# A change to a kernel

A Trainium2 kernel in raw Bass. Each change is traced through the code before it is run; then its result is given, and at the end why.

## The inputs

From the reference program:

~~~python
D_MODEL = 1024
BATCH = 1
SEQ = 256
DEPTH = 2
N_BRANCH = 4
A_HEADS = 4
A_HEAD_DIM = 128
A_WIDTH = A_HEADS * A_HEAD_DIM
IDX_HEADS = 4
IDX_DIM = 64
TOPK_MAX = 256
CB_WIDTH = 512
CB_CONV = 31
CC_WIDTH = 512
CC_CONV = 3
SB_HEADS = 4
SB_HEAD_DIM = 128
SB_WIDTH = SB_HEADS * SB_HEAD_DIM
D_FF = 2816
FFN_CONV = 3
ROPE_THETA = 500000.0
ROT_FRACTION_DIV = 4
BLOCK_Q = 128
NORM_EPS = 1e-6
SPLIT_SIZES = (A_WIDTH, A_WIDTH, A_WIDTH, IDX_HEADS * IDX_DIM, IDX_DIM, IDX_HEADS,
               2 * CB_WIDTH, 3 * CC_WIDTH, 3 * SB_WIDTH, N_BRANCH * D_MODEL)
N_IN = sum(SPLIT_SIZES)
RMS_EPS = 1e-6
Q_BLOCK = 128
MLA_HEADS = 4
MLA_NOPE = 64
MLA_ROPE = 32
MLA_V = 64
MLA_Q_LORA = 256
MLA_KV_LORA = 128
MLA_WIDTH = MLA_HEADS * MLA_V
ROPE_THETA_2 = 10000.0
GDN_HEADS = 4
GDN_DK = 128
GDN_DV = 128
GDN_CONV = 4
GDN_CHUNK = 64
GDN_WIDTH = GDN_HEADS * GDN_DV
MOBA_HEADS = 4
MOBA_DH = 64
MOBA_BLOCK = 256
MOBA_TOPK = 3
MOBA_WIDTH = MOBA_HEADS * MOBA_DH
T5_BUCKETS = 32
def setup_inputs(seed=0):
    out = dict(first_inputs(seed))
    for name, value in second_inputs(seed + 1).items():
        if name != "x":
            out[name + "_2"] = value
    return out
def setup_inputs(seed=0):
    import zlib
    import numpy as np
    out = dict(_drawn_inputs(seed))
    spreads = {}
    factors = {'g_qa': 6.894,
     'g_ka': 6.419,
     'cb_ln_b': 5.441,
     'norm_w_2': 8.0,
     'mla_q_norm_2': 8.0,
     'mla_w_uq_2': 2.901,
     'mla_kv_norm_2': 8.0,
     'gdn_norm_w_2': 8.0,
     't5_table_2': 4.911,
     'final_norm_w_2': 2.782}
    for name, (base, spread) in spreads.items():
        noise = np.random.default_rng([zlib.crc32(name.encode()), seed]).standard_normal(out[name].shape)
        drawn = base * np.exp(spread * noise) if base else spread * noise
        out[name] = __import__('jax').numpy.asarray(drawn.astype(out[name].dtype))
    for name, factor in factors.items():
        out[name] = (out[name] * factor).astype(out[name].dtype)
    return out
~~~

## The kernel

This version passes the check below. Parts that the changes do not touch are left out, as marked.

~~~python
from contextlib import ExitStack
import numpy as np
import concourse.bass as bass
from concourse import mybir
F32 = mybir.dt.float32
I32 = mybir.dt.int32
ALU = mybir.AluOpType
ACT = mybir.ActivationFunctionType
AX = mybir.AxisListType
P = 128
S = 256
D = 1024
L = 2
FF = 2816
NIN1 = 10052
NIN2 = 3752
SLOT = 4 * 512
NSLOT = 3
PART = 2 * 512
NPART = 4
F32R = mybir.dt.float32r
NEG = -1e30
PICKED = -3e38
PL = {}
# ... lines 25 to 30 left out
NPL = _at
ROWS = {"g_q": (0, 128), "g_k": (128, 128), "g_ki": (256, 64)}
CN = {}
# ... lines 34 to 40 left out
NCN = _at
# ... lines 42 to 44 left out
    def __init__(self, sem):
        self.sem, self.n, self.ops, self.seen = sem, 0, [], {}
    def wait(self, *tokens):
        for t in tokens:
            if t is None:
                continue
            if isinstance(t, list):
                self.wait(*t)
            elif self.seen.get(id(t[0]), 0) < t[1]:
                self.seen[id(t[0])] = t[1]
                self.ops.append(lambda e, t=t: e.wait_ge(t[0], t[1]))
    def quiet(self, fn):
        self.ops.append(fn)
    def __call__(self, fn, *after):
        self.wait(*after)
        self.n += 1
        self.ops.append(lambda e: fn(e).then_inc(self.sem, 1))
        return (self.sem, self.n)
    def run(self, e):
        for op in self.ops:
            op(e)
def build(nc, a, out):
    ctx = ExitStack()
    with ctx:
        def sb(name, shape, dt=F32):
            return ctx.enter_context(nc.sbuf_tensor(name, shape, dt))
        def sem(name):
            return ctx.enter_context(nc.semaphore(name))
        banks = [ctx.enter_context(nc.psum_tensor(f"bank{i}", [P, 512], F32)) for i in range(8)]
# ... lines 74 to 93 left out
        fhi = first.enter_context(nc.sbuf_tensor("fhi", [P, 2, 4, S], F32R))
        flo = first.enter_context(nc.sbuf_tensor("flo", [P, 2, 4, S], F32R))
        w1 = first.enter_context(nc.sbuf_tensor("w1", [P, 18568], F32))
        first.close()
        w2 = sb("w2", [P, 24064])
        def part1(o, n):
            assert o + n <= 18568
            return w1[:, o:o + n]
        def c4(ap):
            return ap.rearrange("p (c s) -> p c s", s=S)
# ... lines 104 to 120 left out
        def part2(o, n):
            return w2[:, o:o + n]
# ... lines 123 to 133 left out
        pe, ve, ac, po = (Queue(sem(n)) for n in ("s_pe", "s_dve", "s_act", "s_pool"))
# ... lines 135 to 139 left out
        def con(name, a0=0, a1=None):
            o, w = CN[name]
            return cst[:, o + a0:o + (w if a1 is None else a1)]
        def prm(name, layer, a0=0, a1=None):
            o, w = PL[name]
            o += layer * NPL
            return par[:, o + a0:o + (w if a1 is None else a1)]
        def row(name, layer):
            o, w = ROWS[name]
            return gains[:, layer * 320 + o:layer * 320 + o + w]
        def dma(q, dst, src, s, *after):
            q.wait(*after)
            q.quiet(lambda e: e.dma_start(dst, src).then_inc(s, 16))
        ident = con("ident")
        loads, parts = [], []
        def load(src, cuts):
            k, n = src.shape[1], src.shape[2]
            assert k * n <= SLOT
            for c in cuts:
                parts.append((len(loads),) + c)
            loads.append((src, k, n))
        def load_k8(w, c0, c1):
            for k in (0, 4):
                load(w[:, k:k + 4, c0:c1], [(0, 2, 0, c1 - c0), (2, 4, 0, c1 - c0)])
# ... lines 164 to 181 left out
                def down(i):
                    for k in range(4 * i, min(4 * i + 4, 22), 2):
                        load(w[:, k:k + 2, :], [(0, 2, 0, 512), (0, 2, 512, 1024)])
# ... lines 185 to 208 left out
        def issue(i, *after):
            if i < len(loads):
                src, k, n = loads[i]
                dma(sp, ring[:, i % NSLOT, 0:k * n].rearrange("p (k n) -> p k n", k=k), src,
                    s_slot[i % NSLOT], *after)
# ... lines 214 to 226 left out
        def take():
            j = used[0]
            used[0] += 1
            while cutq[0] <= min(j + NPART - 1, len(parts) - 1) and cutq[0] - NPART < j:
                split_part(cutq[0])
                cutq[0] += 1
            return (j,) + landed.pop(j)
        def done(j, th, tl):
            hi_done[j], lo_done[j] = th, tl
            while cutq[0] <= min(j + NPART, len(parts) - 1):
                split_part(cutq[0])
                cutq[0] += 1
        free = [None] * 8
        turn = {"m": 0, "s": 0}
        def bank(kind):
            b = turn[kind] % 4 + (4 if kind == "s" else 0)
            turn[kind] += 1
            return b, banks[b], free[b]
        def group(o, pairs, *after, start=True, stop=True, tr=False):
            pe.wait(*after)
            tok = None
            for i, (l_, r_) in enumerate(pairs):
                last = i == len(pairs) - 1
                f = (lambda e, l_=l_, r_=r_, i=i, last=last:
                     e.matmul(o, l_, r_, start=start and i == 0, stop=stop and last))
                if last:
                    tok = pe(f)
                else:
                    pe.quiet(f)
            return tok
        def turnover(o, i_, *after):
            k = i_.shape[0]
            return pe(lambda e: e.transpose(o, i_, ident[0:k, 0:k]), *after)
        def vtt(o, i0, i1, op, *after, q=None):
            return (q or ve)(lambda e: e.tensor_tensor(o, i0, i1, op), *after)
        def vts(o, i0, s1, s2, o1, o2, *after, q=None):
            if s2 is None:
                return (q or ve)(lambda e: e.tensor_scalar(o, i0, s1, None, o1), *after)
            return (q or ve)(lambda e: e.tensor_scalar(o, i0, s1, s2, o1, o2), *after)
        def vst(o, i0, s_, i1, o1, o2, *after, q=None):
            return (q or ve)(lambda e: e.scalar_tensor_tensor(out=o, in0=i0, scalar=s_, in1=i1, op0=o1, op1=o2), *after)
        def vcp(o, i_, *after, q=None):
            return (q or ve)(lambda e: e.tensor_copy(o, i_), *after)
        def act(o, i_, f, *after, **kw):
            return ac(lambda e: e.activation(o, i_, f, **kw), *after)
        def half(n):
            return mhalf[:, :].to_broadcast([P, n])
        def bc(ap, shape, ax=1):
            return ap.unsqueeze(ax).to_broadcast(shape)
        def split(h_, l_, src, *after):
            th = act(h_, src, ACT.Copy, *after)
            return [th, vtt(l_, src, h_, ALU.subtract, th)]
        def streamed(nparts, src, t_src, chans=None, toks=None, held=None, k0=0, first_=True, final=True,
                     on=None):
            sh, sl = src
            nb = 2 if toks else (chans + 1) // 2
            if held is None:
                held = [bank("m") for _ in range(nb)]
            for q_ in range(nparts):
                j, wh, wl, th, tl = take()
                kn = wh.shape[1]
                if q_ == 0:
                    pe.wait([h_[2] for h_ in held])
                pe.wait([t_src[c] for c in range(k0 // 2, (k0 + kn + 1) // 2)] if isinstance(t_src, Pairs)
                        else t_src)
                ends = []
                for half_, tok in ((0, th), (1, tl)):
                    pe.wait(tok)
                    w_ = (wh, wl)[half_]
                    todo = []
                    for u in range(2 if toks else chans):
                        for k in range(kn):
                            for s_ in ((sh, sl) if half_ == 0 else (sh,)):
                                if toks:
                                    o = held[u][1][:, 0:toks]
                                    pr = (s_[:, k0 + k, u * P:u * P + P], w_[:, k, 0:toks])
                                    opens = k == 0 and s_ is sh
                                else:
                                    o = held[u // 2][1][:, (u % 2) * S:(u % 2) * S + S]
                                    pr = (w_[:, k, u * P:u * P + P], s_[:, k0 + k, :])
                                    opens = k == 0 and s_ is sh and u % 2 == 0
                                todo.append((o, pr, first_ and q_ == 0 and half_ == 0 and opens,
                                             final and q_ == nparts - 1 and half_ == 1))
                    for n_, (o, pr, st_, sp_) in enumerate(todo):
                        f = (lambda e, o=o, pr=pr, st_=st_, sp_=sp_:
                             e.matmul(o, pr[0], pr[1], start=st_, stop=sp_, skip_group_check=True))
                        if n_ == len(todo) - 1:
                            ends.append(pe(f))
                        else:
                            pe.quiet(f)
                done(j, ends[0], ends[1])
                k0 += kn
                if on:
                    on()
            return held, ends[1]
        assert CN["ident"] == (0, 128)
        dma(sp, x[:, :, :], a["x"][0].rearrange("(t p) d -> p t d", p=P), s_x)
# ... lines 324 to 333 left out
        GAIN = (s_gn, 16)
        CST, PAR, XIN, IDN = (s_c, 16), (s_p, 16), (s_x, 16), (s_id, 16)
# ... lines 336 to 338 left out
        z2 = ve(lambda e: e.memset(ccp[:, :, 0:2], 0.0))
        def normed_T(layer, gname, t_x):
            ts = []
            for tb, nh in ((0, 0), (1, 0), (0, 1), (1, 1)):
                cols = slice(512 * nh, 512 * nh + 512)
                q_ = 2 * tb + nh
                ts.append(act(xn[:, tb, cols], x[:, tb, cols], ACT.Square, t_x[q_], scale=1.0 / 32,
                              accum_out=st[:, q_:q_ + 1]))
            t = vst(st[:, 4:6], st[:, 0:4:2], 1e-6, st[:, 1:4:2], ALU.add, ALU.add, ts)
# ... lines 348 to 370 left out
        def rope(v, nh, half, cos, sin, tmp, t):
            x1, x2 = v[:, :, 0:half], v[:, :, half:2 * half]
            c, s_ = bc(cos, [P, nh, half]), bc(sin, [P, nh, half])
            ts = [vtt(tmp[:, 0], x1, c, ALU.mult, t), vtt(tmp[:, 1], x2, s_, ALU.mult, t),
                  vtt(tmp[:, 2], x2, c, ALU.mult, t), vtt(tmp[:, 3], x1, s_, ALU.mult, t)]
            vtt(x1, tmp[:, 0], tmp[:, 1], ALU.subtract, ts)
            return vtt(x2, tmp[:, 2], tmp[:, 3], ALU.add, ts)
# ... lines 378 to 423 left out
                t = outp(tb, bk, lambda h, kb: (V(h, kb), pt[tb][kb][:, h, :]), tb + 1,
                         [tp[tb], t_v, fr])
                war_pt[tb] = t[0]
                free[b] = t[1]
            yield
        beside = []
        def tick(sides):
            ahead, rest = sides
            for g in list(beside):
                try:
                    next(g)
                except StopIteration:
                    beside.remove(g)
            again = 1 if ahead else 2
            if ahead:
                try:
                    next(ahead[0])
                except StopIteration:
                    ahead.pop(0)
            for _ in range(again):
                if rest:
                    g = rest.pop(0)
                    try:
                        next(g)
                        rest.append(g)
                    except StopIteration:
                        pass
        def drain(sides):
            while sides[0] or sides[1] or beside:
                tick(sides)
        def tables(res):
            t = vcp(posf[:, :], posi[:, :], (s_pos, 16))
# ... lines 456 to 459 left out
            MAGIC = 12582912.0
            TWO = [6.28125, 0.0019350051879882812, 3.019916050561733e-07, 2.0561020951390433e-14]
# ... lines 462 to 489 left out
        def block1(l, t_x):
            t_h = normed_T(l, "g_mix", t_x)
            res = {}
            sides = ([], [])
            hh = (hhi, hlo)
            qk = [A1.rearrange("p (h d) -> p h d", h=8), B1.rearrange("p (h d) -> p h d", h=8)]
            vA = vAf.rearrange("p (t n) -> p t n", t=2)
# ... lines 497 to 501 left out
            F = [(fhi[:, r], flo[:, r]) for r in range(2)]
            def go():
                tick(sides)
            if l == 0:
                sides[0].append(tables(at_start))
            held, t = streamed(4, hh, t_h, chans=4, on=go)
            for p_, (b, bk, _) in enumerate(held):
                tsg = act(sgb[:, 2 * p_:2 * p_ + 2].rearrange("p c s -> p (c s)"), bk[:, :], ACT.Sigmoid, t,
                          res.get("sgb"))
                free[b] = tsg
            held, t = streamed(4, hh, t_h, chans=4, on=go)
            tg = []
            for p_, (b, bk, _) in enumerate(held):
# ... lines 515 to 522 left out
                def add_tap(j, t):
                    last[3] = vtt(cacc[:, 3], cacc[:, 3], tap[:, j % 2], ALU.add, t, last[3], q=po)
                    taps[j % 2] = last[3]
# ... lines 526 to 688 left out
                def outp(tb, bk, pr, nkb, aft):
                    for h in range(4):
                        t = group(bk[:, h * P:h * P + P], [pr(h, kb) for kb in range(nkb)], aft)
                    e_ = split(F[1][0][:, :, tb * P:tb * P + P], F[1][1][:, :, tb * P:tb * P + P],
                               bk[:, :].rearrange("p (h k) -> p h k", h=4), t, res["wo_c"])
                    res["ya", tb] = e_
                    return t, e_
# ... lines 696 to 795 left out
            def short_branch():
                for j in range(3):
                    for c in range(4):
                        wv = prm("cc_w", l, c * 3 + j, c * 3 + j + 1)
                        if j == 0:
                            t = vts(yc[:, c], ccp[:, c, 0:S], wv, None, ALU.mult, None, tc_, PAR, z2)
                        else:
                            t = vst(yc[:, c], ccp[:, c, j:j + S], wv, yc[:, c], ALU.mult, ALU.add, t)
                    yield
                t = vtt(yc, yc, gbS, ALU.mult, t, tb_)
                res["yc"] = split(F[1][0], F[1][1], yc, t)
                yield
            sides[1].append(short_branch())
            mprev = [None] * 4
            for n_b, (bi, key, r) in enumerate(((1, "yb", 0), (2, "yc", 1), (3, "yd", 0), (0, "ya", 1))):
                for hf in range(2):
# ... lines 812 to 828 left out
                    for p_, (b, bk, _) in enumerate(held):
# ... lines 830 to 833 left out
                        if n_b == 0:
                            while ("mask", 1) not in res:
                                tick(sides)
                            mprev[q_] = free[b] = res["sgb"] = vtt(m2, b3, g2, ALU.mult, t, tsg, res["mask", 1])
                        else:
                            free[b] = vtt(g2, b3, g2, ALU.mult, t, tsg)
                            mprev[q_] = res["sgb"] = vtt(m2, m2, g2, ALU.add, free[b], mprev[q_],
                                                         q=ve if n_b == 3 else po)
                        if n_b == 3 and hf == 1:
                            mprev[q_] = split(hhi[:, 2 * q_:2 * q_ + 2], hlo[:, 2 * q_:2 * q_ + 2], m2,
                                              mprev[q_], t_gate)
                res["wo_" + "abcd"[bi]] = t
            drain(sides)
            t_x = row_out((hhi, hlo), mprev, t_x)
            t_h = normed_T(l, "g_ffn", t_x)
            z3 = ve(lambda e: e.memset(gpad[:, :, :, 0:2], 0.0), t_x)
            acc = [bank("s") for _ in range(4)]
            fre = [None, None]
# ... lines 852 to 856 left out
            def down(i6, kn, tf):
                t_nh = [None, None]
                for k in range(0, kn, 2):
                    for nh in range(2):
                        _, t_nh[nh] = streamed(1, F[i6 % 2], tf, toks=512, held=[acc[nh], acc[2 + nh]], k0=k,
                                         first_=i6 == 0 and k == 0, final=i6 == 5 and k == kn - 2)
                        if i6 == 5 and k == kn - 2:
                            add_half(acc, nh, t_nh[nh], t_xo)
                fre[i6 % 2] = t_nh[1]
                return t_nh
            for i6 in range(6):
                n = 4 if i6 < 5 else 2
                held, t = streamed(4, hh, t_h, chans=n)
                ty = [None] * 4
                for p_, (b, bk, _) in enumerate(held):
# ... lines 872 to 883 left out
                    lastg[p_] = ty[2 * p_ + 1]
                held, t = streamed(4, hh, t_h, chans=n)
                t1 = act(sg[:, 0:n], y[:, 0:n], ACT.Sigmoid, ty[0:n])
                t1 = vtt(y[:, 0:n], y[:, 0:n], sg[:, 0:n], ALU.mult, t1)
# ... lines 888 to 899 left out
            return t_xo
        def add_half(acc, nh, t, t_xo):
            for tb in range(2):
                b, bk = acc[2 * tb + nh][0:2]
                xs = x[:, tb, nh * 512:nh * 512 + 512]
                free[b] = t_xo[2 * tb + nh] = vtt(xs, bk[:, :], xs, ALU.add, t)
        def row_out(src, t_src, t_x, order=(0, 1, 2, 3), before=None, on=None):
            acc = [bank("m") for _ in range(4)]
            t_xo = [None] * 4
            for n, c in enumerate(order):
                if before:
                    before(c)
                calm[0] = n > 1
                for nh in range(2):
                    _, t = streamed(1, src, t_src[c], toks=512, held=[acc[nh], acc[2 + nh]], k0=2 * c,
                                    first_=n == 0, final=n == 3, on=on)
                    if n == 3:
                        add_half(acc, nh, t, t_xo)
            calm[0] = False
            return t_xo
        def bias_tiles():
            yield
            for h in range(4):
                b, bk, fr = bank("s")
                t = group(bk[:, 0:S], [(bufB[:, 0:128], bufA[:, h * S:(h + 1) * S])], (s_bi, 64), (s_fl, 16), fr)
                t = vcp(bia[:, h, :], bk[:, 0:S], t)
                free[b] = t
                t_bias[0] = vtt(bia[:, h, 128:256], bia[:, h, 128:256], con("causal"), ALU.add, t)
                yield
        t_bias = [None]
        def block2(l, t_x):
            z4 = ve(lambda e: e.memset(gdp[:, :, :, 0:3], 0.0), t_x)
            dma(ac, wuq[:, :, :], a["mla_w_uq_2"][l].rearrange("(k p) n -> p k n", p=P), s_u, t_x)
            dma(ac, wukv[:, :], a["mla_w_ukv_2"][l], s_u)
            t_wu = (s_u, 32 * (l + 1))
            t_h = normed_T(l, "norm2", t_x)
            res = {}
            sides = ([], [])
            if l == 0:
                for h in range(4):
                    dma(ac, bufA[:, h * S:(h + 1) * S], a["toep"][h], s_bi, (s_sc, 16), t_x)
                dma(ac, bufB[:, 0:128], a["flip"], s_fl)
                sides[1].append(bias_tiles())
            yT = mer
            m0 = xn[:, :, 0:416]
            mtmp = xn[:, :, 416:1024]
            hh = (hhi, hlo)
            def go():
                tick(sides)
            qm = [bufA[:, 0:384].rearrange("p (h d) -> p h d", h=4), bufB[:, 0:384].rearrange("p (h d) -> p h d", h=4)]
            km = [bufA[:, 384:768].rearrange("p (h d) -> p h d", h=4), bufB[:, 384:768].rearrange("p (h d) -> p h d", h=4)]
            vm = [bufA[:, 768:1024], bufB[:, 768:1024]]
            lgs = [bufC[:, :], bufD[:, :]]
            cqT = bufE[:, 0:512].rearrange("p (k s) -> p k s", k=2)
            ckT = bufE[:, 512:768]
            qmT = bufF[:, :].rearrange("p (h s) -> p h s", s=S)
# ... lines 956 to 1021 left out
                def mask(tb, hp):
                    return bc(mk0 if tb == 0 else mk1, [P, 2, P * (tb + 1)])
# ... lines 1024 to 1032 left out
                def mqT(h, tb):
                    return cq[64 * (h % 2):64 * (h % 2) + 64, h // 2, tb * P:tb * P + P]
                def mkT(h, k0, k1):
                    return ck[64 * (h % 2):64 * (h % 2) + 64, h // 2, k0:k1]
                def mask2(tb, hp):
                    return bia[:, hp:hp + 3:2, 128:256] if tb == 0 else bia[:, hp:hp + 3:2, :]
# ... lines 1039 to 1044 left out
            def pair_out(name, c0, gname):
                def outp(tb, bk, pr, nkb, aft):
                    for h in range(4):
                        o = bk[64 * (h % 2):64 * (h % 2) + 64, (h // 2) * P:(h // 2) * P + P]
                        t = group(o, [pr(h, kb) for kb in range(nkb)], aft)
                    e_ = act(yT[:, c0:c0 + 2, tb * P:tb * P + P],
                             bk[:, 0:2 * P].rearrange("p (h k) -> p h k", h=2), ACT.Copy, t)
                    res[name, tb] = e_
                    return t, e_
                return outp
# ... lines 1055 to 1060 left out
            def cell(n):
                o = nst[0]
                nst[0] += n
                return st[:, o:o + n]
# ... lines 1065 to 1081 left out
            def decay_prep(t_rows):
                b, bk, fr = bank("s")
                for tb in range(2):
                    t = turnover(bk[:, 8 * tb:8 * tb + 8], rows8[:, tb * P:tb * P + P], t_rows, fr)
                free[b] = tbg = vcp(bg, bk[:, 0:16].rearrange("p (t n) -> p t n", t=2), t)
                t = act(beta, bg[:, :, 0:4], ACT.Sigmoid, tbg)
                ta = vtt(t4a, bg[:, :, 4:8], bc(prm("dtb", l), [P, 2, 4]), ALU.add, tbg)
                t1 = act(t4b, t4a, ACT.Abs, ta)
                t1 = act(t4b, t4b, ACT.Exp, t1, scale=-1.0)
                t1 = act(t4b, t4b, ACT.Ln, t1, bias=1.0)
                t2 = act(ea, prm("alog", l), ACT.Exp)
                t1 = vst(t4a, t4a, 0.0, t4b, ALU.max, ALU.add, t1, t2)
                t1 = vst(gv, t4a, -1.0, bc(ea, [P, 2, 4]), ALU.mult, ALU.mult, t1, t)
                for _ in range(3):
                    yield
                b, bk, fr = bank("s")
                for tb in range(2):
                    t = group(bk[:, 16 * tb:16 * tb + 4], [(con("tri"), gv[:, tb])], t1, fr)
                    t = group(bk[:, 16 * tb + 4:16 * tb + 8], [(con("blk"), gv[:, tb])])
                    t = group(bk[:, 16 * tb + 8:16 * tb + 12], [(con("half0"), gv[:, tb])])
                    t = group(bk[:, 16 * tb + 12:16 * tb + 16], [(con("half1"), gv[:, tb])])
                v = bk[:, 0:32].rearrange("p (t n) -> p t n", t=2)
                t2 = vcp(gc, v[:, :, 0:4], t)
                t3 = vts(ngc, v[:, :, 0:4], -1.0, None, ALU.mult, None, t)
                t4 = vtt(edl, v[:, :, 4:8], gc, ALU.subtract, t2)
                t5 = act(gend.rearrange("p t c h -> p t (c h)"), v[:, :, 8:16], ACT.Exp, t3, t4)
                t6 = act(egc, gc, ACT.Exp, t2)
                t7 = act(edl, edl, ACT.Exp, t4)
                free[b] = [t4, t5]
                res["dec"] = [t3, t7]
                yield
            nz = [0]
            lastg = [None, None]
            def conv4(dst, ci, tag):
                held, t = streamed(4, hh, t_h, chans=4, on=go)
                te = []
                for p_, (b, bk, _) in enumerate(held):
                    free[b] = t1 = act(gdp[:, p_, :, 3:259], bk[:, :].rearrange("p (c s) -> p c s", c=2), ACT.Copy,
                                       t, lastg[p_], z4)
                    te.append(t1)
                war = res.get("silu")
                def taps():
                    tj = [None] * 4
                    for p_ in range(2):
                        for k4 in range(4):
                            for j in range(2):
                                c = 2 * p_ + j
                                wv = prm("gdn_w", l, (ci + c) * 4 + k4, (ci + c) * 4 + k4 + 1)
                                if k4 == 0:
                                    tj[c] = vts(dst[:, c], gdp[:, p_, j, 0:S], wv, None, ALU.mult, None, te[p_])
                                else:
                                    tj[c] = vst(dst[:, c], gdp[:, p_, j, k4:k4 + S], wv, dst[:, c],
                                                ALU.mult, ALU.add, tj[c])
                        lastg[p_] = tj[2 * p_:2 * p_ + 2]
                        if p_ == 0:
                            yield
                    tm_ = []
                    for p_ in range(2):
                        d2 = dst[:, 2 * p_:2 * p_ + 2].rearrange("p c s -> p (c s)")
                        tmp = sgb[:, 2 * p_:2 * p_ + 2].rearrange("p c s -> p (c s)")
                        t1 = act(tmp, d2, ACT.Sigmoid, tj[2 * p_:2 * p_ + 2], war)
                        tm_.append((d2, tmp, t1))
                    yield
                    for d2, tmp, t1 in tm_:
                        res["silu"] = t1 = vtt(d2, d2, tmp, ALU.mult, t1)
                    res[tag] = t1
                    yield
                g = taps()
                next(g)
                beside.append(g)
            ktk = big[:, 20 * S:24 * S].rearrange("p (t n) -> p t n", t=2)
# ... lines 1153 to 1155 left out
            LT = bufI[:, :].rearrange("p (t n) -> p t n", t=2)
            AT = bufJ[:, :].rearrange("p (t n) -> p t n", t=2)
            qg = vc
            TT, Mm = halves(part2(23040, 1024)), halves(bufH)
            T_ = halves(big[:, 4 * S:8 * S])
            BT = halves(yT[:, 2:6].rearrange("p c s -> p (c s)"))
            WT = kc
            U = qc
            Ut = U.rearrange("p h s -> p (h s)").rearrange("p (t n) -> p t n", t=2)
            Sst = [gs[:, h // 2, h % 2] for h in range(4)]
            def delta():
                def turned(src, q_, tag, junk, after=None):
                    out_, tn_ = [], []
                    for tb in range(2):
                        b, bk, fr = bank("s")
                        for h in range(4):
                            t = turnover(bk[:, h * P:h * P + P], src[:, h, tb * P:tb * P + P], fr, res[tag])
                        tn_ += [act(junk[:, (4 * tb + h) * P:(4 * tb + h + 1) * P], bk[:, h * P:h * P + P],
                                    ACT.Square, t, after, accum_out=ss[:, q_, tb, h:h + 1]) for h in range(4)]
                        free[b] = tn_[-4:]
                        out_.append((b, bk))
                    t = vts(ss[:, q_], ss[:, q_], 1e-6, None, ALU.add, None, tn_)
                    return out_, vtt(rs[:, q_].rearrange("p t h -> p (t h)"), ss[:, q_].rearrange("p t h -> p (t h)"),
                                     half(8), ALU.pow, t, q=po)
                while "kc" not in res:
                    yield
                kb_, tk_ = turned(kc, 0, "kc", bufH)
                yield
                yield
                t1 = vtt(r1, rs[:, 0], beta, ALU.mult, tk_, res["dec"])
                t4 = vst(cw, r1, -1.0, egc, ALU.mult, ALU.mult, t1)
                t5 = vtt(ckk, rs[:, 0], edl, ALU.mult, tk_)
                for tb, (b, bk) in enumerate(kb_):
                    v3 = bk[:, :].rearrange("p (h d) -> p h d", h=4)
                    vtt(ktk[:, tb].rearrange("p (h d) -> p h d", h=4), v3, bc(cw[:, tb], [P, 4, P], 2),
# ... lines 1191 to 1194 left out
                def q4(v):
                    return v.rearrange("p (h d) -> p h d", h=4)
                def scores(tb, src, dst, dec, *after):
                    b, bk, fr = bank("s")
                    for h in range(4):
                        t = group(bk[:, h * P:h * P + P],
                                  [(kc[:, h, tb * P:tb * P + P], src[:, h, tb * P:tb * P + P])], fr, *after)
                    for h in range(4):
                        sl = slice(h * P, h * P + P)
                        tt = vst(dst[:, tb, sl], bk[:, sl], rs[:, 0, tb, h:h + 1], dec[:, tb, sl],
                                 ALU.mult, ALU.mult, t, *after)
                    free[b] = tt
                    return tt
# ... lines 1208 to 1216 left out
                    tDm.append(act(Dm[:, tb], Dm[:, tb], ACT.Exp, tt))
                    b, bk, fr = bank("s")
                    for h in range(4):
                        t = turnover(bk[:, h * P:h * P + P], r1[:, tb, h:h + 1].to_broadcast([P, P]), fr, t1)
                    t_r1.append((b, bk, t))
                yield
                for tb, (b, bk, t) in enumerate(t_r1):
                    td = vtt(q4(Dm[:, tb]), q4(Dm[:, tb]), bc(con("tri"), [P, 4, P]), ALU.mult, tDm[tb])
                    free[b] = tDm[tb] = vtt(LT[:, tb], Dm[:, tb], bk[:, :], ALU.mult, t, td)
                yield
                yield
                for tb in range(2):
                    tt = scores(tb, kc, LT, LT, tDm[tb])
                    l3 = q4(LT[:, tb])
                    res["L", tb] = vtt(l3, l3, bc(con("strict"), [P, 4, P]), ALU.mult, tt)
                yield
                def others():
                    while "qc" not in res:
                        yield
                    yield
                    yield
                    _, tq = turned(qc, 1, "qc", bufJ)
                    yield
                    tq = vts(rs[:, 1], rs[:, 1], float(P) ** -0.5, None, ALU.mult, None, tq)
                    res["rqq"] = tq = vtt(r3, rs[:, 1], rs[:, 1], ALU.mult, tq)
                    for tb in range(2):
                        res["A", tb] = scores(tb, qc, AT, Dm, tq)
                    yield
                    while "vc" not in res:
                        yield
                    yield
                    yield
                    tt3 = []
                    for tb in range(2):
                        b, bk, fr = bank("s")
                        for h in range(4):
                            t = turnover(bk[:, h * P:h * P + P], vc[:, h, tb * P:tb * P + P], fr, res["vc"])
                        free[b] = vtt(q4(vb[:, tb]), q4(bk[:, :]), bc(beta[:, tb], [P, 4, P], 2), ALU.mult, t)
                        tt3.append(free[b])
                        yield
                    for tb in range(2):
                        b, bk, fr = bank("s")
                        for h in range(4):
                            t = turnover(bk[:, h * P:h * P + P], egc[:, tb, h:h + 1].to_broadcast([P, P]), fr)
                        free[b] = vtt(qg[:, :, tb * P:tb * P + P], qc[:, :, tb * P:tb * P + P], q4(bk[:, :]),
                                      ALU.mult, t, tt3)
                        res["qg"] = free[b]
                        yield
                beside.append(others())
                cur = {}
                for lv in range(6):
                    tB = [vtt(BT[tb].rearrange("p (h d) -> p h d", h=4),
                              LT[:, tb].rearrange("p (h d) -> p h d", h=4),
# ... lines 1270 to 1326 left out
                            res["A", 1])
                    free[b] = t
                    tW.append(t)
                yield
                while "qg" not in res:
                    yield
                yield
                tqg = res["qg"]
                tS = None
                for c in range(4):
                    tb, hf = c // 2, c % 2
                    rows = slice(64 * hf, 64 * hf + 64)
                    cols = slice(tb * P + 64 * hf, tb * P + 64 * hf + 64)
# ... lines 1340 to 1348 left out
                    def one(o, pr, *after, start=False, stop=False):
                        return pe(lambda e: e.matmul(o, pr[0], pr[1], start=start, stop=stop,
                                                     skip_group_check=True), *after)
                    bo, bko, fro = bank("s")
                    if c:
                        for h in range(4):
                            one(bko[:, h * 64:h * 64 + 64], (Sst[h], qg[:, h, cols]), tqg, fro, start=h == 0)
                    if c < 3:
                        b, bk, fr = bank("s")
# ... lines 1358 to 1406 left out
            (b, bk, fr) = bank("m")
            pe.wait(fr, list(t_h))
            j, wh, wl, th, tl = take()
            ends = []
            for half_, tok in ((0, th), (1, tl)):
                pe.wait(tok)
                prs = [((wh, wl)[half_][:, k, :], s_[:, k, :]) for k in range(8)
                       for s_ in ((hhi, hlo) if half_ == 0 else (hhi,))]
                ends.append(group(bk[0:8, 0:S], prs, start=half_ == 0, stop=half_ == 1))
            done(j, *ends)
            rows8 = part2(23040, S)[0:8]
            free[b] = t_rows = act(rows8, bk[0:8, 0:S], ACT.Copy, ends[1])
            sides[0].append(decay_prep(t_rows))
            sides[0].append(delta())
            conv4(qc, 0, "qc")
            held, t = streamed(4, hh, t_h, toks=416, on=go)
            tm = []
            for tb, (b, bk, _) in enumerate(held):
                free[b] = act(m0[:, tb], bk[:, 0:416], ACT.Copy, t)
                tm.append(free[b])
            sides[1].append(latent())
            conv4(vc, 8, "vc")
            t_pad += lastg
            cq = gm[:, 0:512].rearrange("p (c s) -> p c s", s=S)
            ck = gm[:, 512:1024].rearrange("p (c s) -> p c s", s=S)
            cv = gm[:, 1024:1536].rearrange("p (t n) -> p t n", t=2)
            held, t = streamed(4, hh, t_h, chans=4, on=go)
            ins = []
            for p_, (b, bk, _) in enumerate(held):
                dst = (cq if p_ == 0 else ck).rearrange("p c s -> p (c s)")
                free[b] = act(dst, bk[:, :], ACT.Copy, t, scale=0.125 if p_ == 0 else 1.0)
                ins.append(free[b])
            def silu_of(b, bk, dst, tmp, *after):
                d2 = dst.rearrange("p c s -> p (c s)")
                t1 = act(tmp, bk[:, :], ACT.Sigmoid, *after)
                free[b] = vtt(d2, bk[:, :], tmp, ALU.mult, t1)
                return free[b]
            heldv, heldg = [bank("m") for _ in range(2)], [bank("m")]
            t, tv = both(heldv, heldg, t_h, go)
            for tb, (b, bk, _) in enumerate(heldv):
                free[b] = res["cv"] = act(cv[:, tb], bk[:, 0:256], ACT.Copy, t)
            res["moba_in"] = ins
            tcg = silu_of(heldg[0][0], heldg[0][1], cgs, sgb[:, 0:2].rearrange("p c s -> p (c s)"), t, res["silu"])
            held, t = streamed(4, hh, t_h, chans=2, on=go)
            tmg = silu_of(held[0][0], held[0][1], mgs, sgb[:, 2:4].rearrange("p c s -> p (c s)"), t, res["silu"])
            held, t = streamed(4, hh, t_h, chans=4, on=go)
            t_last = t
            while ("moba", 1) not in res or "T_free" not in res:
                tick(sides)
            tfin = [None] * 4
            def finish(c, *after):
                tfin[c] = split(hhi[:, 2 * c:2 * c + 2], hlo[:, 2 * c:2 * c + 2], yT[:, 2 * c:2 * c + 2],
                                t_last, *after)
            for name, c0, g, tg_ in (("mla", 0, mgs, tmg), ("moba", 6, cgs, tcg)):
                finish(c0 // 2, vtt(yT[:, c0:c0 + 2], yT[:, c0:c0 + 2], g, ALU.mult, tg_, res[name, 0],
                                    res[name, 1]))
            for p_, (b, bk, _) in enumerate(held):
                res["zs"] = silu_of(b, bk, zs[:, 2 * p_:2 * p_ + 2],
                                    sgb[:, 2 * p_:2 * p_ + 2].rearrange("p c s -> p (c s)"), t, tcg, tmg,
                                    res["T_free"])
            def rest_of(c):
                if c in (1, 2) and tfin[c] is None:
                    drain(sides)
                    for c_ in (1, 2):
                        finish(c_, res["gdn", c_ - 1])
            return row_out(hh, tfin, t_x, (0, 3, 1, 2), before=rest_of, on=go)
        def both(hv, hg, t_h, go):
            pe.wait([h_[2] for h_ in hv + hg], list(t_h))
            k0 = 0
            for q_ in range(4):
                j, wh, wl, th, tl = take()
                ends = []
                for half_, tok in ((0, th), (1, tl)):
                    pe.wait(tok)
                    w_ = (wh, wl)[half_]
                    for u in range(4):
                        for k in range(2):
                            for s_ in ((hhi, hlo) if half_ == 0 else (hhi,)):
                                opens = q_ == 0 and half_ == 0 and k == 0 and s_ is hhi and u != 3
                                if u < 2:
                                    o = hv[u][1][:, 0:256]
                                    l_, r_ = s_[:, k0 + k, u * P:u * P + P], w_[:, k, 0:256]
                                else:
                                    o = hg[0][1][:, (u - 2) * S:(u - 2) * S + S]
                                    l_, r_ = w_[:, k, u * P:u * P + P], s_[:, k0 + k, :]
                                stp = q_ == 3 and half_ == 1
                                f = (lambda e, o=o, l_=l_, r_=r_, opens=opens, stp=stp:
                                     e.matmul(o, l_, r_, start=opens, stop=stp, skip_group_check=True))
                                if u == 3 and k == 1 and (half_ == 1 or s_ is hlo):
                                    ends.append(pe(f))
                                else:
                                    pe.quiet(f)
                done(j, ends[0], ends[1])
                k0 += 2
                go()
            return ends[1], None
        fnw = mer[:, 0:4].rearrange("p c s -> p (c s)")
        t_x = [XIN] * 4
        for l in range(L):
            t_x = block1(l, t_x)
        for l in range(L):
            t_x = block2(l, t_x)
        dma(ac, fnw, a["final_w"], s_fn, t_x)
        ts = [act(xn[:, tb], x[:, tb], ACT.Square, t_x, accum_out=st[:, tb:tb + 1]) for tb in range(2)]
        t = vts(st[:, 2:4], st[:, 0:2], 1.0 / D, 1e-6, ALU.mult, ALU.add, ts)
        t = vtt(st[:, 4:6], st[:, 2:4], half(2), ALU.pow, t, q=po)
        for tb in range(2):
# ... lines 1514 to 1520 left out
        def _(e):
            sp.run(e)
        @block.gpsimd
        def _(e):
            po.run(e)
        @block.scalar
        def _(e):
            ac.run(e)
        @block.vector
        def _(e):
            ve.run(e)
        @block.tensor
        def _(e):
            pe.run(e)
def shape_constants():
    c = np.zeros((P, NCN), np.float32)
    def put(name, m):
        o, w = CN[name]
        c[0:m.shape[0], o:o + w] = m
# ... lines 1540 to 1574 left out
        def ch(v):
            v = v.reshape(-1, v.shape[-1] // P, P)
            return v.transpose(2, 1, 0).reshape(P, -1)
        def rows(v):
            return np.broadcast_to(v[None, :], (P, v.shape[0]))
# ... lines 1580 to 1591 left out
BIGS = ["x", "w_in", "w_oa", "w_ob", "w_oc", "w_od", "w_merge", "w_ffn_gate", "w_ffn_up", "w_ffn_down",
        "w_in_2", "mla_w_uq_2", "mla_w_ukv_2", "w_out_2", "t5_table_2"]
def kernel(**inputs):
# ... lines 1595 to 1604 left out
    for n, v in feed.items():
        arrays[f"in_{n}"] = v
        a[n] = nc.dram_tensor(f"in_{n}", v.shape, mybir.dt.from_np(v.dtype), kind="ExternalInput").ap()
    out = nc.dram_tensor("out_x", (1, S, D), F32, kind="ExternalOutput").ap()
    scratch = nc.dram_tensor("toeplitz", (4, 512), F32, kind="Internal")
# ... lines 1610 to 1616 left out
~~~

## The check

Each version is built for the chip and then run in the instruction-level simulator with its race detector on. The run must end, and the outputs must be finite and agree with the reference within bounds. A version can fail by a data race, a semaphore race, a deadlock, NaN or inf, wrong values, a read of memory that it has not written, or a refusal by the build. The simulator fills memory that was never written with NaN and refuses most reads of bytes that still belong to an earlier tile.

## Change 1, to the kernel above

~~~diff
--- before.py
+++ after.py
@@ -277,7 +277,7 @@
             th = act(h_, src, ACT.Copy, *after)
             return [th, vtt(l_, src, h_, ALU.subtract, th)]
         def streamed(nparts, src, t_src, chans=None, toks=None, held=None, k0=0, first_=True, final=True,
-                     on=None):
+                     on=None, mid=None):
             sh, sl = src
             nb = 2 if toks else (chans + 1) // 2
             if held is None:
@@ -314,6 +314,8 @@
                             ends.append(pe(f))
                         else:
                             pe.quiet(f)
+                    if mid and half_ == 0:
+                        mid()
                 done(j, ends[0], ends[1])
                 k0 += kn
                 if on:
@@ -427,6 +429,12 @@
                 free[b] = t[1]
             yield
         beside = []
+        def tick_ahead(ahead):
+            if ahead:
+                try:
+                    next(ahead[0])
+                except StopIteration:
+                    ahead.pop(0)
         def tick(sides):
             ahead, rest = sides
             for g in list(beside):
@@ -435,11 +443,7 @@
                 except StopIteration:
                     beside.remove(g)
             again = 1 if ahead else 2
-            if ahead:
-                try:
-                    next(ahead[0])
-                except StopIteration:
-                    ahead.pop(0)
+            tick_ahead(ahead)
             for _ in range(again):
                 if rest:
                     g = rest.pop(0)
@@ -903,7 +907,7 @@
                 b, bk = acc[2 * tb + nh][0:2]
                 xs = x[:, tb, nh * 512:nh * 512 + 512]
                 free[b] = t_xo[2 * tb + nh] = vtt(xs, bk[:, :], xs, ALU.add, t)
-        def row_out(src, t_src, t_x, order=(0, 1, 2, 3), before=None, on=None):
+        def row_out(src, t_src, t_x, order=(0, 1, 2, 3), before=None, on=None, mid=None):
             acc = [bank("m") for _ in range(4)]
             t_xo = [None] * 4
             for n, c in enumerate(order):
@@ -912,7 +916,7 @@
                 calm[0] = n > 1
                 for nh in range(2):
                     _, t = streamed(1, src, t_src[c], toks=512, held=[acc[nh], acc[2 + nh]], k0=2 * c,
-                                    first_=n == 0, final=n == 3, on=on)
+                                    first_=n == 0, final=n == 3, on=on, mid=mid)
                     if n == 3:
                         add_half(acc, nh, t, t_xo)
             calm[0] = False
@@ -946,6 +950,8 @@
             hh = (hhi, hlo)
             def go():
                 tick(sides)
+            def step():
+                tick_ahead(sides[0])
             qm = [bufA[:, 0:384].rearrange("p (h d) -> p h d", h=4), bufB[:, 0:384].rearrange("p (h d) -> p h d", h=4)]
             km = [bufA[:, 384:768].rearrange("p (h d) -> p h d", h=4), bufB[:, 384:768].rearrange("p (h d) -> p h d", h=4)]
             vm = [bufA[:, 768:1024], bufB[:, 768:1024]]
@@ -1092,7 +1098,7 @@
                 t2 = act(ea, prm("alog", l), ACT.Exp)
                 t1 = vst(t4a, t4a, 0.0, t4b, ALU.max, ALU.add, t1, t2)
                 t1 = vst(gv, t4a, -1.0, bc(ea, [P, 2, 4]), ALU.mult, ALU.mult, t1, t)
-                for _ in range(3):
+                for _ in range(5):
                     yield
                 b, bk, fr = bank("s")
                 for tb in range(2):
@@ -1113,7 +1119,7 @@
             nz = [0]
             lastg = [None, None]
             def conv4(dst, ci, tag):
-                held, t = streamed(4, hh, t_h, chans=4, on=go)
+                held, t = streamed(4, hh, t_h, chans=4, on=go, mid=step)
                 te = []
                 for p_, (b, bk, _) in enumerate(held):
                     free[b] = t1 = act(gdp[:, p_, :, 3:259], bk[:, :].rearrange("p (c s) -> p c s", c=2), ACT.Copy,
@@ -1179,9 +1185,11 @@
                                      half(8), ALU.pow, t, q=po)
                 while "kc" not in res:
                     yield
+                for _ in range(2):
+                    yield
                 kb_, tk_ = turned(kc, 0, "kc", bufH)
-                yield
-                yield
+                for _ in range(4):
+                    yield
                 t1 = vtt(r1, rs[:, 0], beta, ALU.mult, tk_, res["dec"])
                 t4 = vst(cw, r1, -1.0, egc, ALU.mult, ALU.mult, t1)
                 t5 = vtt(ckk, rs[:, 0], edl, ALU.mult, tk_)
@@ -1220,6 +1228,7 @@
                         t = turnover(bk[:, h * P:h * P + P], r1[:, tb, h:h + 1].to_broadcast([P, P]), fr, t1)
                     t_r1.append((b, bk, t))
                 yield
+                yield
                 for tb, (b, bk, t) in enumerate(t_r1):
                     td = vtt(q4(Dm[:, tb]), q4(Dm[:, tb]), bc(con("tri"), [P, 4, P]), ALU.mult, tDm[tb])
                     free[b] = tDm[tb] = vtt(LT[:, tb], Dm[:, tb], bk[:, :], ALU.mult, t, td)
@@ -1229,6 +1238,7 @@
                     tt = scores(tb, kc, LT, LT, tDm[tb])
                     l3 = q4(LT[:, tb])
                     res["L", tb] = vtt(l3, l3, bc(con("strict"), [P, 4, P]), ALU.mult, tt)
+                yield
                 yield
                 def others():
                     while "qc" not in res:
@@ -1330,7 +1340,6 @@
                 yield
                 while "qg" not in res:
                     yield
-                yield
                 tqg = res["qg"]
                 tS = None
                 for c in range(4):
@@ -1419,7 +1428,7 @@
             sides[0].append(decay_prep(t_rows))
             sides[0].append(delta())
             conv4(qc, 0, "qc")
-            held, t = streamed(4, hh, t_h, toks=416, on=go)
+            held, t = streamed(4, hh, t_h, toks=416, on=go, mid=step)
             tm = []
             for tb, (b, bk, _) in enumerate(held):
                 free[b] = act(m0[:, tb], bk[:, 0:416], ACT.Copy, t)
@@ -1430,7 +1439,7 @@
             cq = gm[:, 0:512].rearrange("p (c s) -> p c s", s=S)
             ck = gm[:, 512:1024].rearrange("p (c s) -> p c s", s=S)
             cv = gm[:, 1024:1536].rearrange("p (t n) -> p t n", t=2)
-            held, t = streamed(4, hh, t_h, chans=4, on=go)
+            held, t = streamed(4, hh, t_h, chans=4, on=go, mid=step)
             ins = []
             for p_, (b, bk, _) in enumerate(held):
                 dst = (cq if p_ == 0 else ck).rearrange("p c s -> p (c s)")
@@ -1442,14 +1451,14 @@
                 free[b] = vtt(d2, bk[:, :], tmp, ALU.mult, t1)
                 return free[b]
             heldv, heldg = [bank("m") for _ in range(2)], [bank("m")]
-            t, tv = both(heldv, heldg, t_h, go)
+            t, tv = both(heldv, heldg, t_h, go, step)
             for tb, (b, bk, _) in enumerate(heldv):
                 free[b] = res["cv"] = act(cv[:, tb], bk[:, 0:256], ACT.Copy, t)
             res["moba_in"] = ins
             tcg = silu_of(heldg[0][0], heldg[0][1], cgs, sgb[:, 0:2].rearrange("p c s -> p (c s)"), t, res["silu"])
-            held, t = streamed(4, hh, t_h, chans=2, on=go)
+            held, t = streamed(4, hh, t_h, chans=2, on=go, mid=step)
             tmg = silu_of(held[0][0], held[0][1], mgs, sgb[:, 2:4].rearrange("p c s -> p (c s)"), t, res["silu"])
-            held, t = streamed(4, hh, t_h, chans=4, on=go)
+            held, t = streamed(4, hh, t_h, chans=4, on=go, mid=step)
             t_last = t
             while ("moba", 1) not in res or "T_free" not in res:
                 tick(sides)
@@ -1469,8 +1478,8 @@
                     drain(sides)
                     for c_ in (1, 2):
                         finish(c_, res["gdn", c_ - 1])
-            return row_out(hh, tfin, t_x, (0, 3, 1, 2), before=rest_of, on=go)
-        def both(hv, hg, t_h, go):
+            return row_out(hh, tfin, t_x, (0, 3, 1, 2), before=rest_of, on=go, mid=step)
+        def both(hv, hg, t_h, go, step):
             pe.wait([h_[2] for h_ in hv + hg], list(t_h))
             k0 = 0
             for q_ in range(4):
@@ -1496,6 +1505,8 @@
                                     ends.append(pe(f))
                                 else:
                                     pe.quiet(f)
+                    if half_ == 0:
+                        step()
                 done(j, ends[0], ends[1])
                 k0 += 2
                 go()
~~~

### Trace

1. The diff, hunk by hunk.
- `streamed` gains `mid`, called after the hi-half matmuls of each part. No new instruction or bank.
- `tick_ahead` is cut out of `tick`; it advances `sides[0][0]` only.
- `row_out` passes `mid` on; `block1` passes none.
- `step()` in `block2` calls `tick_ahead(sides[0])`.
- `decay_prep`: 3 yields become 5 before the `tri`/`blk` matmuls into an "s" bank.
- `conv4` passes `mid=step`.
- `delta`: 2 yields before `turned(kc, ...)`, and 4 instead of 2 after it, while the banks `kb_` are held.
- One more yield while the banks `t_r1` are held, and one more before `others` is appended.
- The yield between `while "qg" not in res` and `tqg = res["qg"]` is removed. It touches `qg` (= `vc`), `qc` (= `U`) and the token on `s_dve`.
- The remaining `streamed` calls, `both` and `row_out` in `block2` get `step`.

2. New pacing. Each weight part that goes through `streamed`, `both` or `row_out` in `block2` now gives `step` (ahead only), then `go` (`beside`, then ahead, then rest). `decay_prep` and `delta` advance twice per part; `taps`, `others` and `latent` advance once. Operands, shapes and allocations are unchanged, so the build is handed the same instructions in another order. Semaphore numbers are assigned at emission by `self.n += 1`, and a token exists only after its producer is queued, so reordering creates no wait on a later-queued instruction.

3. Does `step` break an open PSUM group? The open group sits in `bank("m")`, banks 0 to 3. The printed side work uses `bank("s")`, where `b = turn[kind] % 4 + 4`, banks 4 to 7. The Trainium skill, "PSUM — Partial Sum Buffer", states that a first matmul clears bits in its own bank only. A `start=True` in banks 4 to 7 between the hi and lo halves therefore leaves the partial sums alone. `ends[0]` is taken before `mid()`, so `done` gets the same tokens.

4. `decay_prep` during `conv4(qc, 0, "qc")`, four parts. Step 0 emits the prologue and yields (1). Go 0, step 1, go 1 and step 2 give yields 2 to 5. Go 2 emits the matmuls and sets `res["dec"]`. Step 3 pops the generator and go 3 starts `delta`. `delta` reads `res["dec"]` only after that pop, so the key exists. The matmuls wait on `t1, fr`, as written.

5. Are `kb_` banks handed out again while held? `free[b] = tn_[-4:]` covers only the Square reads, so a third further `bank("s")` call would overwrite the first held bank before `ktk` is formed. The call that sets `res["kc"]` is left out. If it is set by go 3, the `toks=416` stream runs: step 0 second yield, go 0 `turned`, step 1, go 1, step 2, then go 2 resumes. That window contains one full tick (go 1) plus the rest phase of go 0 and the beside phase of go 2. The old window of two yields was as wide, two ticks. `latent()` is appended only after this stream, and `bias_tiles` takes four banks in its first five advances, at or before the `qc` stream. The window holds no third call.

6. `t_r1`: two yields are one step plus one go, so exactly one beside phase and one rest phase fall inside, as with the single yield before. Whether `latent` takes two banks in one advance is in lines left out; the exposure is not widened.

7. The removed yield. The writer in `others` is:
`for tb in range(2): ... free[b] = vtt(qg[:, :, tb*P:tb*P+P], qc[:, :, tb*P:tb*P+P], ..., t, tt3); res["qg"] = free[b]; yield`.
The key is set already at `tb = 0`, covering columns 0:128. Columns 128:256 are emitted one go later.
Old order: tick N, `others` sets the `tb = 0` token, and `delta` leaves the loop and yields. Tick N+1, `beside` runs first and sets the `tb = 1` token, then `delta` reads it. If `delta` stood at the loop, that yield made `tqg` the token of the last write.
New order: in go N, `others` sets the `tb = 0` token; `tick_ahead` follows in the same call, the loop exits, and `tqg` is the `tb = 0` token. The `tb = 1` instruction is not yet queued.

8. Is `delta` at the loop by then? `others` needs, at one advance per go: 2 yields, `turned(qc)`, the `A` scores, `res["vc"]` (set two gos after `conv4(vc)` returns), 2 yields, two `vb` trips, then `qg`. That is 9 gos at the least, so `delta` has about 18 advances for six levels and the `tW` stage. The yields in those stages are left out. `delta` misses the window only if it arrives at go N+1 or later; arrival at any earlier point, including the step after go N, takes the early token. The six levels received no added yields, so they run at double pace while `others` does not, which favours early arrival.

9. Follow the early token through `for c in range(4)`.
- c = 0: `if c:` skips the `qg` matmul.
- c = 1: `cols` = 64:128, covered by the `tb = 0` token.
- c = 2: `cols` = 128:192. `one(bko[...], (Sst[h], qg[:, h, cols]), tqg, fro, ...)` is a TensorE read of bytes that the `tb = 1` VectorE instruction writes. The printed waits are `tqg`, a smaller `s_dve` count that `seen` already holds, and `fro`, which belongs to whichever bank comes round.
- c = 3: `cols` = 192:256, the same.
No printed line orders that write before these reads. A later `s_dve` wait through `tS` could do so, but those lines are left out.

10. The second alias. `U = qc`, and `Ut[:, 0]` is the first 512 flat columns, which are heads 0 and 1 of `qc`, all 256 positions. The `tb = 1` instruction reads `qc[:, :, 128:256]`, inside that range. After go N, the step of the next part advances `delta` once more before `others` runs again. So two advances of chunk 0 are queued ahead of that read. A write to `Ut[:, 0]` there would have only the `tb = 0` token available. The writer of `Ut` is left out, so this is a second exposure, not a shown fault; it would be an unordered access or a read of overwritten `qc`.

11. Remaining places. `res["A", 1]` is read after six levels and set on the fourth advance of `others`; a missing key there is unlikely. The reader of `t_pad` is left out. `rest_of` still drains before `finish`, and `drain` uses plain ticks.

12. Weighing. Steps 3 to 6 close. Step 7 shows that the removed yield was the only printed thing that made `tqg` cover both halves of `qg`. If `delta` waits at the loop, which step 8 makes likely, the early token is taken on every run, since emission order is fixed. No printed line then makes the matmuls for c = 2 and 3 wait on the second write, and chunk 0 runs ahead of the last read of `qc`. The race detector should report this before outputs are compared; wrong finite values rank second, and a pass needs a late arrival of `delta`. The forecast is a data race.

Verdict before the run: it fails with a data race (chance of passing: 33 in 100).

### Result

The version failed with a data race.

~~~text
RaceCondition: Single-core race (core 0)
WRITE(w2) without proper synchronization with prior op READ(w2) which is DVE instruction #1243, but this WRITE is only synchronized with DVE instructions through #1242.
Prior Instruction I-6454 : DVE TensorTensor wait:S[s_pe]>=1289 out=[dt.float32@w2_set+4224:[[24064, 128], [256, 4], [1, 128]]] in=[dt.float32@w2_set+2176:[[24064, 128], [256, 4], [1, 128]], dt.float32@bank4_set:[[512, 128], [1, 512]]] op=AluOpType.mult  update:S[s_dve]++1
Current Instruction I-6456 : DVE TensorCopy wait:S[s_pe]>=1293 out=[dt.float32@w2_set+1542144:[[24064, 64], [1, 512]]] in=[dt.float32@bank5_set+32768:[[512, 64], [1, 512]]]  update:S[s_dve]++1
~~~

## Trying a fix

Step 10 found it, from the early key of step 7: DVE #1243 is the `tb = 1` product, reading `qc` at 2048 + 128. I-6456 writes `Ut[64:128, 0]` at 64 * 24064 + 2048, synchronized only through #1242. `res["qg"]` is to mean both halves.

~~~diff
--- before.py
+++ after.py
@@ -1271,5 +1271,6 @@
                         free[b] = vtt(qg[:, :, tb * P:tb * P + P], qc[:, :, tb * P:tb * P + P], q4(bk[:, :]),
                                       ALU.mult, t, tt3)
-                        res["qg"] = free[b]
+                        if tb == 1:
+                            res["qg"] = free[b]
                         yield
                 beside.append(others())
~~~

`delta` can leave its loop only once the `tb = 1` product is queued, and `tqg` is then that product's token, whose higher count covers `tb = 0` too. This restores the order of the passing kernel there, and also covers the `qg` reads of chunks 2 and 3. `others` does not wait on `delta`, so the loop ends. The remaining risk is a second fault of the faster pacing in left-out lines, such as a held bank; a pass is likely. Chance of passing: 86 in 100.

The patched version passed the check.

The run confirms that publishing the key after both trips closes the reported race and that no second fault was hidden behind it in the check; the patched version was not run on a chip. The patch cures the fault. It gives up a start of chunk 0 ahead of the `tb = 1` product; the pacing by `step` and the removed yield stay. The waits that carry `tqg` to the copy are in lines left out.

## Why change 1 failed

The rule comes from the message: two VectorE instructions in queue order are not thereby ordered for the check, so a write over bytes that an earlier one reads needs a wait that covers that read, directly or through another engine, or an explicit drain. In the kernel before the change `delta` advanced once per `go` and reached its loop after both trips, so `tqg` was the last trip's token.

Harm on a chip from the reported pair is unsettled. The Trainium skill, "VectorE: DVE Perf Modes", measures stale same-engine read-after-write, while its model holds an instruction whose output changes start quadrant, which likely applies to this copy.

The trace in hindsight. Step 7 decided it together with the alias of step 10: the removed yield hands `delta` the `tb = 0` token, and the patched version changes which token that is. Step 12 calls that yield the only printed thing that made `tqg` cover both halves; the single advance of `delta` per go, which `step` ends, also kept `delta` behind both trips.

Step 10 ranked second what was reported. It looked for a chunk 0 write ahead of the read, while the message shows a write on partitions 64:128, likely chunk 1, queued behind it. Step 10 also puts the whole read of `qc` inside `Ut[:, 0]`; only heads 0 and 1 lie there, and heads 2 and 3 lie in `Ut[:, 1]`. Its two advances of chunk 0 are not shown either, since the yields of the chunk are left out and an arrival in the step after go N gives only one. Step 2 says that operands are unchanged, but `bank("s")` hands out banks in the order of the calls, so another order can give an instruction another bank. The `qg` matmul reads of step 9 were not reported, and the token of the patched version covers them.

The result settles the doubt of step 8: `delta` arrived early enough. Steps 5, 6, 8, 9, 10 and 11 rested on left-out lines. "Chunk 0 runs ahead of the last read" in step 12 holds for the start of the chunk, since no yield stands between `tqg = res["qg"]` and `for c in range(4)`.

To carry over. When a yield is removed or a generator is advanced more often, check every key it polls that is assigned inside a loop: which trip's token is read, and which writes to aliased buffers (`U = qc`) depended on the last trip's token.
